# A change to a kernel

A Trainium2 kernel in raw Bass. Each change is traced through the code before it is run; then its result is given, and at the end why.

## The inputs

From the reference program:

~~~python
D_MODEL = 2048
BATCH = 1
SEQ = 512
DEPTH = 1
HEAD_DIM = 128
NSA_HEADS = 8
NSA_KV_GROUPS = 2
NSA_HPG = NSA_HEADS // NSA_KV_GROUPS
FOX_HEADS = 8
CMP_BLOCK = 32
CMP_STRIDE = 16
SLC_BLOCK = 64
SLC_TOPK = 16
WINDOW = 512
Q_BLOCK = 128
REL_BUCKETS = 32
REL_MAX_DIST = 128
D_FF = 5632
CONV_WIDTH = 3
EPS = 1e-6
NEG_INF = -1e30
FORCED_SCORE = 1e4
NSA_Q_DIM = NSA_HEADS * HEAD_DIM
NSA_KV_DIM = NSA_KV_GROUPS * HEAD_DIM
FOX_DIM = FOX_HEADS * HEAD_DIM
IN_SPLITS = (NSA_Q_DIM, NSA_KV_DIM, NSA_KV_DIM, NSA_KV_DIM, NSA_KV_DIM, NSA_KV_DIM, NSA_KV_DIM,
             3 * NSA_HEADS, FOX_DIM, FOX_DIM, FOX_DIM, FOX_HEADS, D_MODEL, D_MODEL)
D_IN = NSA_Q_DIM + 6 * NSA_KV_DIM + 3 * NSA_HEADS + 3 * FOX_DIM + FOX_HEADS + 2 * D_MODEL
kernel_name = "nsa_fox_gated_hybrid_block"
_drawn_inputs = setup_inputs
def setup_inputs(seed: int = 0) -> dict:
    key = jax.random.key(seed)
    ks = jax.random.split(key, 24)
    f32 = jnp.float32
    def w(k, shape, fan_in):
        return jax.random.normal(k, shape, f32) * fan_in ** -0.5
    def gain(k, shape):
        return 1.0 + 0.02 * jax.random.normal(k, shape, f32)
    return {
        "x": jax.random.normal(ks[0], (BATCH, SEQ, D_MODEL), f32),
        "attn_norm_g": gain(ks[1], (DEPTH, D_MODEL)),
        "w_in": w(ks[2], (DEPTH, D_MODEL, D_IN), D_MODEL),
        "cmp_pos_k": 0.1 * jax.random.normal(ks[3], (DEPTH, CMP_BLOCK, HEAD_DIM), f32),
        "cmp_w1_k": w(ks[4], (DEPTH, CMP_BLOCK * HEAD_DIM, HEAD_DIM), CMP_BLOCK * HEAD_DIM),
        "cmp_w2_k": w(ks[5], (DEPTH, HEAD_DIM, HEAD_DIM), HEAD_DIM),
        "cmp_pos_v": 0.1 * jax.random.normal(ks[6], (DEPTH, CMP_BLOCK, HEAD_DIM), f32),
        "cmp_w1_v": w(ks[7], (DEPTH, CMP_BLOCK * HEAD_DIM, HEAD_DIM), CMP_BLOCK * HEAD_DIM),
        "cmp_w2_v": w(ks[8], (DEPTH, HEAD_DIM, HEAD_DIM), HEAD_DIM),
        "rel_bias_table": 0.5 * jax.random.normal(ks[9], (REL_BUCKETS, NSA_HEADS), f32),
        "fox_forget_bias": 3.0 + 0.5 * jax.random.normal(ks[10], (DEPTH, FOX_HEADS), f32),
        "w_branch_nsa": w(ks[11], (DEPTH, NSA_Q_DIM, D_MODEL), NSA_Q_DIM),
        "w_branch_fox": w(ks[12], (DEPTH, FOX_DIM, D_MODEL), FOX_DIM),
        "w_out": w(ks[13], (DEPTH, D_MODEL, D_MODEL), D_MODEL),
        "ffn_norm_g": gain(ks[14], (DEPTH, D_MODEL)),
        "w_up": w(ks[15], (DEPTH, D_MODEL, 2 * D_FF), D_MODEL),
        "conv_w": w(ks[16], (DEPTH, CONV_WIDTH, D_FF), CONV_WIDTH),
        "conv_b": 0.02 * jax.random.normal(ks[17], (DEPTH, D_FF), f32),
        "w_down": w(ks[18], (DEPTH, D_FF, D_MODEL), D_FF),
        "final_norm_g": gain(ks[19], (D_MODEL,)),
    }
def setup_inputs(seed=0):
    import zlib
    import numpy as np
    out = dict(_drawn_inputs(seed))
    spreads = {}
    factors = {'attn_norm_g': 8.0,
     'cmp_pos_k': 8.0,
     'cmp_pos_v': 11.323,
     'ffn_norm_g': 3.572,
     'conv_b': 5.309,
     'final_norm_g': 8.491}
    for name, (base, spread) in spreads.items():
        noise = np.random.default_rng([zlib.crc32(name.encode()), seed]).standard_normal(out[name].shape)
        drawn = base * np.exp(spread * noise) if base else spread * noise
        out[name] = __import__('jax').numpy.asarray(drawn.astype(out[name].dtype))
    for name, factor in factors.items():
        out[name] = (out[name] * factor).astype(out[name].dtype)
    return out
~~~

## The kernel

This version passes the check below. Parts that the changes do not touch are left out, as marked.

~~~python
from contextlib import ExitStack
from collections import namedtuple
import concourse.bass as bass
from concourse import mybir
P = 128
SEQ, D_MODEL, D_FF = 512, 2048, 5632
HEADS, GROUPS = 8, 2
TOK = SEQ // P
KT = D_MODEL // P
CMP_BLOCK, CMP_STRIDE = 32, 16
N_CMP = SEQ // CMP_STRIDE - 1
CP = 32
# ... lines 13 to 18 left out
SCALE = float(P) ** -0.5
# ... lines 20 to 24 left out
S_KV = 0
S_KW = S_KV + 4
S_QN = S_KW + 12
# ... lines 28 to 40 left out
def slot(c, per=0, i=None):
    if i is None:
        return Slot(c, c // 2, c % 2)
    return Slot(i * per + c, i * (per // 2) + c // 2, c % 2)
class Chain:
    def __init__(self, eng, sem):
        self.eng, self.sem, self.base, self.k, self.per, self.i = eng, sem, 0, 0, 0, None
    def link(self, ins):
        self.k += 1
        ins.then_inc(self.sem, 1)
        at = self.base + self.k
        self.eng.wait_ge(self.sem, at if self.i is None else self.i * self.per + at)
    def enter(self, i, per):
        self.base, self.k, self.i, self.per = self.base + self.k, 0, i, per
# ... lines 55 to 57 left out
def build(nc, x, attn_norm_g, w_in, cmp_pos_k, cmp_w1_k, cmp_w2_k, cmp_pos_v, cmp_w1_v, cmp_w2_v,
# ... lines 59 to 63 left out
    KB = 1024
# ... lines 65 to 68 left out
    A_, M_, Y_ = 160 * KB, 112 * KB, 144 * KB
    h_hi = at("h_hi", 0, [P, KT, SEQ], F32R)
    h_lo = at("h_lo", 32 * KB, [P, KT, SEQ], F32R)
    w_raw = at("w_raw", 64 * KB, [P, 2, 2048])
    w_hi = at("w_hi", 80 * KB, [P, 2, 2048], F32R)
    w_lo = at("w_lo", 96 * KB, [P, 2, 2048], F32R)
# ... lines 75 to 77 left out
    q_n = at("q_n", M_ + 28 * KB, [P, SEQ])
# ... lines 79 to 111 left out
    q_f = at("q_f", A_, [P, SEQ])
# ... lines 113 to 123 left out
    a_hi = at("a_hi", M_, [P, 4, SEQ], F32R)
    a_lo = at("a_lo", M_ + 8 * KB, [P, 4, SEQ], F32R)
# ... lines 126 to 129 left out
    sq3 = at("sq3", M_ + 24 * KB, [P, 512])
# ... lines 131 to 140 left out
    fb = at("fb", Y_ + 15 * KB + 896, [HEADS, 1])
    tabx = at("tabx", Y_ + 15 * KB + 928, [33, 8])
    ss, mx, nmx, sm, rr = (st[:, 0:16], st[:, 16:28], st[:, 28:40], st[:, 40:52], st[:, 52:64])
    G_ATTN, G_FFN, C_B, C_W, C_POS = 0, 16, 32, [76, 120, 164], 208
    pb = [ctx.enter_context(nc.psum_tensor(f"bank{b}", [P, 512], F32)) for b in range(8)]
# ... lines 146 to 148 left out
    def sem(name):
        return ctx.enter_context(nc.semaphore(name))
# ... lines 151 to 156 stand in the diff
    ident_in, const_in = sem("ident_in"), sem("const_in")
    x_loaded = [sem(f"x_loaded{c}") for c in range(4)]
# ... lines 159 to 163 left out
        sem(n) for n in ("ss_done", "sqrt_in", "sqrt_out", "rep_ok", "rep_used", "rbc_ps", "rbc_ok"))
    wg_hi_ok, wg_ok, gl_ps, gl_ok, gt_ps, gates_ok, fz_ok, fe_ok, fcum_ok, c_out = (
        sem(n) for n in ("wg_hi_ok", "wg_ok", "gl_ps", "gl_ok", "gt_ps", "gates_ok", "fz_ok", "fe_ok", "fcum_ok", "c_out"))
# ... lines 167 to 170 left out
        sem(n) for n in ("gelu_ok", "kc_ps", "kc_ok", "g4_ok", "vc_ps", "vc_ok"))
    bn_loaded = [sem("bn_loaded0"), sem("bn_loaded1")]
    q_ready = sem("q_ready")
# ... lines 174 to 183 left out
    fproj = sem("fproj")
    fs_ready, fs_read, fmax_ready, fexp_done, fr_ready, fp_ready = (
        sem(n) for n in ("fs_ready", "fs_read", "fmax_ready", "fexp_done", "fr_ready", "fp_ready"))
    fv_ps, fv_ok, ft_ready, ft_act, ft_dve, fpv_done, fo_read = (
        sem(n) for n in ("fv_ps", "fv_ok", "ft_ready", "ft_act", "ft_dve", "fpv_done", "fo_read"))
    mh_ok, ml_ok = sem("mh_ok"), sem("ml_ok")
    xr_loaded, wo_done, x1_add, x1_put, x1t_ps, x1t_read = (
        sem(n) for n in ("xr_loaded", "wo_done", "x1_add", "x1_put", "x1t_ps", "x1t_read"))
# ... lines 192 to 194 left out
    v_read, ah_ok, a_ok = sem("v_read"), sem("ah_ok"), sem("a_ok")
    dn_done, dn_add = sem("dn_done"), sem("dn_add")
    gf_in, sq3_done, xg_ok, rs3_ok, o_act, o_dve, stored = (
        sem(n) for n in ("gf_in", "sq3_done", "xg_ok", "rs3_ok", "o_act", "o_dve", "stored"))
# ... lines 199 to 211 left out
    def hold(eng, on, value):
        eng.wait_ge(on, value)
        eng.sem_inc(waits_met["sp" if eng is nc.sync else "dve" if eng is nc.vector else "pool"], 1)
    block = ctx.enter_context(nc.Block())
    @block.sync
    def _(sp):
        def load(s, src, **view):
            hold(sp, w_ready, s.n + 1)
            sp.dma_start(w_raw[:, s.par, :].rearrange("p (k n) -> p k n", **view), src).then_inc(w_loaded[s.par], 16)
# ... lines 221 to 235 left out
        for kv in range(2):
            for q in range(2):
# ... lines 238 to 241 left out
                for half, done in ((0, w1_loaded), (1, w_loaded[s.par])):
                    sp.dma_start(w_raw[:, s.par, 1024 * half:1024 * half + 1024].rearrange("p (j n) -> p j n", n=P),
                                 w1[kv][q, :, half]).then_inc(done, 16)
# ... lines 245 to 293 left out
        last = S_FF + 12 * (CHUNKS - 1)
# ... lines 295 to 304 left out
    def _(pe):
        mm = nc.tensor.matmul
        pe.sem_inc(w_used, 2)
        def three(dst, l_hi, l_lo, r_hi, r_lo, first, final):
# ... lines 309 to 316 stand in the diff
                last = three(pb[bank][:], w_hi[:, s.par, w], w_lo[:, s.par, w], h_hi[:, k, :], h_lo[:, k, :],
# ... lines 318 to 323 stand in the diff
                if free is not None:
                    pe.wait_ge(*free(t))
                for k in range(4):
                    w = slice(k * 512, k * 512 + 512)
                    tk = slice(t * P, t * P + P)
                    last = three(pb[banks + t][:], a[:, k0 + k, tk], b[:, k0 + k, tk], w_hi[:, s.par, w],
                                 w_lo[:, s.par, w], first and k == 0, final and k == 3)
                if final and t < TOK - 1:
                    last.then_inc(done, 1)
            last.then_inc(w_used, 1)
# ... lines 334 to 340 left out
        def transpose_x(k):
            pe.wait_ge(x_loaded[k // 4], 16)
            if k >= 4:
                pe.wait_ge(xl_done, k - 3)
            for t in range(TOK):
                last = nc.tensor.transpose(pb[4 + k % 4][:, t * P:t * P + P], x_in[:, t, k * P:k * P + P], ident[:])
            last.then_inc(xt_ready, 1)
        for k in range(3):
            transpose_x(k)
        for k in range(KT + 8):
            if k + 3 < KT:
# ... lines 352 to 360 stand in the diff
                pe.wait_ge(cols_ok, 1)
                mm(pb[3][0:8, 0:512], tabx[:], onehot[:, 0:512], start=True, stop=True)
# ... lines 363 to 369 left out
        for k in range(KT):
            last = three(pb[2][0:NG, :], wg_hi[:, k, :], wg_lo[:, k, :], h_hi[:, k, :], h_lo[:, k, :], k == 0, k == KT - 1)
        last.then_inc(gl_ps, 1)
        for j in range(2):
            pe.wait_ge(kv_done, j + 1)
            slot_cols(slot(2 + j), j)
# ... lines 376 to 379 left out
        last.then_inc(gt_ps, 1)
        with pe.Fori(0, 2) as i:
# ... lines 382 to 388 stand in the diff
                    pe.wait_ge(xs_ok, i + 1)
                    pe.wait_ge(halves_ok, i + 1)
                wh, wl = (w[:, s.par, :].rearrange("p (h j n) -> p j h n", h=2, n=P) for w in (w_hi, w_lo))
                for j in range(8):
                    last = three(pb[2][0:X_COLS, 0:2 * P].rearrange("p (h n) -> p h n", h=2), xs_hi[:, 8 * q + j, :], xs_lo[:, 8 * q + j, :],
                                 wh[:, j], wl[:, j], q == 0 and j == 0, q == 1 and j == 7)
                last.then_inc(w_used, 1)
# ... lines 396 to 402 left out
        for kv in range(2):
            for half in range(2):
# ... lines 405 to 411 stand in the diff
        pe.wait_ge(g4_ok, 1)
        pe.wait_ge(vt_ok, 4)
        for g in range(GROUPS):
# ... lines 415 to 420 stand in the diff
            b, c = S_PLACE[i]
            dst = pb[b][:, c:c + P * (i + 1)]
# ... lines 423 to 426 left out
        def transposes(js, bank, lt):
            for j in js:
                c = PT_COL[j] - PT_COL[js[0]]
                for i in range(j, TOK):
                    last = nc.tensor.transpose(pb[bank][:, c + (i - j) * P:c + (i - j) * P + P],
# ... lines 432 to 435 left out
        def nsa_step(s, g, filler):
            pe.wait_ge(q_ready, s + 1)
            pe.wait_ge(ns_read, s * 9 + 18)
            for i in range(TOK):
                last = mm(pb[g][:, CP * i:CP * i + CP], q_n[:, i * P:i * P + P], kc_fm[:, g * CP:g * CP + CP],
                          start=True, stop=True)
            last.then_inc(ns_ready, 1)
            for u, kind in enumerate((4, 8)):
                for k, i in enumerate(TILES):
# ... lines 445 to 459 stand in the diff
                    last = nc.tensor.transpose(pb[5][:, 256:384], p_cmp[:].rearrange("p t c -> p (t c)"), ident[:])
                last.then_inc(nt_ready, 1)
# ... lines 462 to 474 left out
        with pe.Fori(0, 3) as it:
            nsa_step(it * 2, 0, slot(S_QN + 1, 2, it))
            nsa_step(it * 2 + 1, 1, slot(S_QN + 2, 2, it))
        nsa_step(6, 0, slot(S_QN + 7))
        nsa_step(7, 1, slot(S_GA))
        def merge(base, which):
            def iteration(c, per, i, nth, pairs, more):
                for pair in range(2):
                    for j in range(1 - pair, 2):
                        pe.wait_ge(gate_read[which], nth + (2 * pair + j + 1))
                        slot_cols(slot(c + 3 * pair + j, per, i), j)
                    s = slot(c + 3 * pair + 2, per, i)
                    pe.wait_ge(w_ready, s.n + 3)
                    pe.wait_ge(y_ok, 2 * which + 2)
                    pe.wait_ge(br_read[which], pairs + (pair + 1))
                    for j in range(2):
                        for k in range(8):
                            w = slice(k * 2 * P + j * P, k * 2 * P + j * P + P)
                            last = three(pb[2 + j][:], w_hi[:, s.par, w], w_lo[:, s.par, w], y_hi[:, k, :], y_lo[:, k, :],
                                         k == 0, k == 7)
                    last.then_inc(w_used, 1)
                if more:
                    pe.wait_ge(gate_read[which], nth + 5)
                    slot_cols(slot(c + 6, per, i), 0)
            with pe.Fori(0, 3 if which else 4) as i:
                iteration(base, 6, i, i * 4, i * 2, True)
# ... lines 501 to 509 stand in the diff
        def fox_step(h, c, per, i, fill):
            pe.wait_ge(fproj, h * 3 + 4)
            for k, t in enumerate(TILES):
                pe.wait_ge(fs_read, h * 4 + (7 if k == 1 else 5 + k))
# ... lines 514 to 520 stand in the diff
                last = nc.tensor.transpose(pb[4][:, j * P:j * P + P], vf_fm[:, j * P:j * P + P], ident[:])
            last.then_inc(fv_ps, 1)
            pe.wait_ge(fp_ready, h + 1)
            pe.wait_ge(ft_act, h * 2 + 2)
# ... lines 525 to 530 stand in the diff
                fox_slot(slot(c + 1, per, i), h * 3 + 4, (c + 1) % 2)
            pe.wait_ge(fo_read, h + 1)
            pe.wait_ge(fv_ok, h + 2)
# ... lines 534 to 539 left out
            if fill > 1:
                fox_slot(slot(c + 2, per, i), h * 3 + 5, c % 2)
# ... lines 542 to 569 left out
        slot_cols(s0, 0, range(0, 8))
        x1_transposes(3)
        slot_cols(s0, 0, range(8, 12))
        for k in range(12, KT):
            pe.wait_ge(h3_lo, k - 11)
            slot_cols(s0, 0, [k])
        slot_cols(slot(S_U0 + 1), 1, range(0, 8))
# ... lines 577 to 580 left out
        slot_cols(slot(S_U0 + 1), 1, range(8, KT))
        for j in (2, 3):
            pe.wait_ge(up_read, j - 1)
            slot_cols(slot(S_U0 + j), j % 2)
        def v_slots(c, per, i, u_n):
            for j in range(4):
                if j < 2:
                    pe.wait_ge(up_read, u_n + (3 + j))
                else:
                    pe.wait_ge(v_read, u_n + (j - 1))
# ... lines 591 to 596 stand in the diff
        pe.wait_ge(x1_add, 16)
        with pe.Fori(0, CHUNKS - 1) as c:
            v_slots(S_FF, 12, c, c * 4)
            for j in range(4):
# ... lines 601 to 604 left out
                slot_cols(slot(S_FF + 4 + j, 12, c), j % 2)
# ... lines 606 to 610 left out
    def _(act):
        A = nc.scalar.activation
        own = Chain(act, act_own)
        def hi(s):
# ... lines 615 to 620 stand in the diff
        act.dma_start(rows[32:64, 2, :], cmp_pos_v[0]).then_inc(const_in, 16)
        act.wait_ge(cols_ok, 1)
# ... lines 623 to 630 stand in the diff
            A(sq_junk[:], x_in[:, t, :], ACT.Square, accum_out=ss[:, t:t + 1]).then_inc(ss_done, 1)
        act.wait_ge(sqrt_in, 1)
        A(ss[:, 8:12], ss[:, 4:8], ACT.Sqrt).then_inc(sqrt_out, 1)
        act.wait_ge(wg_loaded, 64)
        A(wg_hi[:], wg_raw[:], ACT.Copy).then_inc(wg_hi_ok, 1)
        act.wait_ge(r_ok, 1)
        act.dma_start(r_dram, r_sb[:]).then_inc(r_out, 16)
        hi(slot(2))
        act.wait_ge(r_out, 16)
        act.dma_start(e_dram.rearrange("(h p) c -> h p c", p=P),
                      bass.AP(tensor=r_dram.tensor, offset=P - 1, ap=[[R_LEN, HEADS], [-1, P], [1, SEQ]])).then_inc(e_out, 16)
        act.wait_ge(fz_ok, 1)
        own.link(A(fz[:, 1], fz[:, 2], ACT.Abs))
        own.link(A(fz[:, 1], fz[:, 1], ACT.Exp, scale=-1.0))
        A(fz[:, 1], fz[:, 1], ACT.Ln, bias=1.0).then_inc(fe_ok, 1)
# ... lines 646 to 652 stand in the diff
            hi(slot(S_KW + 1, 6, i))
            act.wait_ge(kv_done, i * 2 + 2)
            act.wait_ge(w_used, i * 6 + (S_KW - 1 + 3))
            for g in range(GROUPS):
                A(xs_hi[:, :, g * CP:g * CP + CP], strides(i, g), ACT.Copy)
            A(xs_hi[:, :, 2 * CP:X_COLS], positions(i), ACT.Copy).then_inc(xs_hi_ok, 1)
# ... lines 659 to 676 stand in the diff
                last = A(lt[:, cols_], lt[:, cols_], ACT.Exp, bias=nmx[:, c + i:c + i + 1], accum_out=sm[:, c + i:c + i + 1])
            return last
        def nsa_step(s, head, fill):
            hi(fill)
            act.wait_ge(cmp_shift, s + 1)
            A(p_cmp[:], p_cmp[:], ACT.Exp).then_inc(exp_done, 1)
# ... lines 683 to 686 left out
            for u in range(2):
                act.wait_ge(nt_ready, s * 6 + (3 * u + 1) + 6)
                act.wait_ge(npv_done, s * 2 + (u + 1))
                A(pt_n[:, 0:512], pb[5][:], ACT.Copy).then_inc(nt_act, 1)
                act.wait_ge(nt_ready, s * 6 + (3 * u + 3) + 6)
                n = 384 if u == 0 else 256
                A(pt_n[:, 1024:1024 + n], pb[5][:, 0:n], ACT.Copy).then_inc(nt_act, 1)
            act.wait_ge(npv_done, s * 2 + 3)
            A(y32[:, ds(head, 1), :].rearrange("p a n -> p (a n)"), pb[7][:], ACT.Copy).then_inc(no_read, 1)
        act.sem_inc(nt_act, 2)
        act.sem_inc(no_read, 1)
        with act.Fori(0, 3) as it:
            nsa_step(it * 2, it, slot(S_QN + 2, 2, it))
            nsa_step(it * 2 + 1, it + 4, slot(S_QN + 3, 2, it))
        nsa_step(6, 3, slot(S_QN + 8))
        nsa_step(7, 7, slot(S_GA + 1))
        def merge(base, which):
            def iteration(c, per, i, count, last):
                for pair in range(2):
                    for j in range(2):
                        act.wait_ge(gate_read[which], count + (2 * pair + j + 3))
                        A(gate_t[:, j, :], gate_t[:, j, :], ACT.Sigmoid).then_inc(sig_done[which], 1)
                        if pair or j:
                            hi(slot(c + 3 * pair + j + 2, per, i))
# ... lines 711 to 713 left out
                    hi(slot(c + 3 * pair + 4, per, i))
                if not last:
                    hi(slot(c + 8, per, i))
            hi(slot(base + 2))
            if which == 0:
                act.wait_ge(npv_done, 2 * HEADS + 1)
                act.wait_ge(no_read, HEADS + 1)
            else:
                act.wait_ge(fpv_done, HEADS + 1)
                act.wait_ge(fo_read, HEADS + 1)
            for q in range(2):
                A(y_hi[:, 4 * q:4 * q + 4, :], y32[:, 4 * q:4 * q + 4, :], ACT.Copy).then_inc(yh_ok, 1)
# ... lines 726 to 730 left out
        def merged_hi(q):
            act.wait_ge(br_read[1], 8 if q < 3 else 9)
            A(h_hi[:, 4 * q:4 * q + 4, :], m32[:, 4 * q:4 * q + 4, :], ACT.Copy).then_inc(mh_ok, 1)
        merge(S_GA, 0)
        act.sem_inc(ft_act, 2)
        act.sem_inc(fo_read, 1)
        act.sem_inc(fv_ok, 1)
        hi(slot(S_FOX + 3))
        def fox_step(h, c, per, i, fill):
# ... lines 740 to 744 left out
            A(vf_tm[:].rearrange("p j d -> p (j d)"), pb[4][:], ACT.Copy).then_inc(fv_ok, 1)
            act.wait_ge(ft_ready, h * 3 + 1)
            A(pt_f[:, 0:512], pb[5][:], ACT.Copy).then_inc(ft_act, 1)
            act.wait_ge(ft_ready, h * 3 + 3)
            A(pt_f[:, 1024:1280], pb[5][:, 0:256], ACT.Copy).then_inc(ft_act, 1)
# ... lines 750 to 753 left out
            A(y32[:, ds(h, 1), :].rearrange("p a n -> p (a n)"), pb[7][:], ACT.Copy).then_inc(fo_read, 1)
# ... lines 755 to 760 left out
        act.wait_ge(w_used, S_WO + 2)
        for c in range(4):
            act.dma_start(x1[:, :, 512 * c:512 * c + 512], x_t[:, :, 512 * c:512 * c + 512]).then_inc(xr_loaded, 16)
        def wo_out(g):
            for t in range(TOK):
                act.wait_ge(x1_add, g * 4 + (t + 1))
                own.link(A(sq2[:], x1_new[:, t, :], ACT.Square, accum_out=x1_ss(g, t)))
                A(x1[:, t, ds(g * 512, 512)], x1_new[:, t, :], ACT.Copy).then_inc(x1_put, 1)
# ... lines 769 to 776 left out
        act.sem_inc(x1t_read, 4)
        with act.Fori(0, 3) as g:
# ... lines 779 to 782 left out
            hi(slot(S_WO + 5, 4, g))
            wo_trans(g)
        own.leave(3)
        for sub in range(1, 4):
            hi(slot(S_WO + 12 + sub + 1))
            act.wait_ge(x1t_read, 16)
            A(h_hi[:, 4 * sub - 4:4 * sub, :], m32[:, 4 * sub - 4:4 * sub, :], ACT.Copy).then_inc(hh_ok, 1)
        wo_out(3)
        act.wait_ge(w_used, S_U0 + 2)
        for k in range(4):
            act.wait_ge(x1t_ps, 12 + (k + 2))
            A(h_hi[:, 12 + k, :], pb[4 + k][:], ACT.Copy, scale=cols[:, G_FFN + 12 + k:G_FFN + 13 + k]).then_inc(h3_hi, 1)
        hi(slot(S_U0 + 1))
        act.wait_ge(sqrt_in, 2)
        A(nmx[:, 4:8], nmx[:, 0:4], ACT.Sqrt).then_inc(sqrt_out, 1)
        hi(slot(S_U0 + 2))
        def conv_tap(n, f, j):
            if not isinstance(n, int) or n >= 2:
                act.wait_ge(g_ok, n - 1)
            act.wait_ge(up_read, n + 1)
            A(conv_t[:, j % 2, :], u_pad[:, j % 2, 2:SEQ + 2], ACT.Identity, bias=cols[:, ds(f + C_B, 1)],
              scale=cols[:, ds(f + C_W[2], 1)]).then_inc(tap2, 1)
            act.wait_ge(tap0, n + 1)
            A(conv_t[:, j % 2, :], conv_t[:, j % 2, :], ACT.Gelu_apprx_tanh).then_inc(gelu2, 1)
        def hidden_hi(n, j):
            act.wait_ge(v_read, n + 1)
            A(a_hi[:, j, :], a_t[:, j % 2, :], ACT.Copy).then_inc(ah_ok, 1)
        for j in range(4):
            if j in (1, 2):
                hi(slot(S_U0 + j + 2))
            conv_tap(j, j, j)
        with act.Fori(0, CHUNKS - 1) as c:
            for j in range(4):
                hi(slot(S_FF + j + 1, 12, c))
                hidden_hi(c * 4 + j, j)
            for j in range(4):
                hi(slot(S_FF + 5 + j, 12, c))
                conv_tap(c * 4 + (4 + j), c * 4 + (4 + j), j)
            for j in range(4):
                hi(slot(S_FF + 9 + j, 12, c))
        tail = S_FF + 12 * (CHUNKS - 1)
        for j in range(4):
            hi(slot(tail + j + 1))
            hidden_hi(4 * (CHUNKS - 1) + j, j)
# ... lines 827 to 832 stand in the diff
            act.sem_inc(sq3_done, 1)
        act.wait_ge(sqrt_in, 3)
        A(nmx[:, 4:8], nmx[:, 0:4], ACT.Sqrt).then_inc(sqrt_out, 1)
        act.wait_ge(rs3_ok, 1)
        act.wait_ge(xg_ok, 3)
        for t in range(TOK):
            A(x1[:, t, 0:1536], x1[:, t, 0:1536], ACT.Copy, scale=rr[:, t:t + 1]).then_inc(o_act, 1)
    @block.vector
    def _(dve):
        V = nc.vector
        own = Chain(dve, dve_own)
        link = own.link
# ... lines 845 to 850 stand in the diff
            dve.wait_ge(sqrt_out, nth)
            link(V.reciprocal(t0, t0))
            link(V.tensor_tensor(t1, v, t0, ALU.mult))
            link(V.tensor_tensor(t1, t1, t0, ALU.mult))
            link(V.tensor_scalar(t1, t1, -0.5, 1.5, ALU.mult, ALU.add))
            link(V.tensor_tensor(dst, t0, t1, ALU.mult))
        link(V.memset(tabx[32:33, :], NEG))
        dve.sem_inc(w_ready, 2)
# ... lines 859 to 864 left out
        dve.wait_ge(cols_ok, 1)
        for k in range(KT):
# ... lines 867 to 874 stand in the diff
        V.tensor_copy(r_sb[:, 0:512], pb[3][0:8, 0:512])
        V.tensor_copy(r_sb[:, 512:R_LEN], pb[2][0:8, 0:P]).then_inc(r_ok, 1)
        dve.wait_ge(ss_done, TOK)
        rstd(ss[:, 0:4], ss[:, 4:8], ss[:, 8:12], ss[:, 12:16], rr[:, 0:4], 1)
# ... lines 879 to 882 left out
        V.tensor_tensor(wg_lo[:], wg_raw[:], wg_hi[:].bitcast(F32), ALU.subtract).then_inc(wg_ok, 1)
        lo(slot(2))
# ... lines 885 to 887 left out
        def kv_out(n, bank, after):
            dve.wait_ge(w_used, after + 3)
            V.tensor_tensor(kv_fm[:, ds(n, 1), :].rearrange("p a n -> p (a n)"), pb[bank][:], rbc[:], ALU.mult).then_inc(kv_done, 1)
# ... lines 891 to 895 left out
        V.tensor_scalar(fz[:, 2], gl[0:HEADS, :], fb[:], None, ALU.add).then_inc(fz_ok, 1)
        dve.wait_ge(fz_ok, 1)
        link(V.tensor_scalar(fz[:, 0], fz[:, 2], 0.0, None, ALU.min))
        dve.wait_ge(fe_ok, 1)
        link(V.tensor_tensor(fz[:, 2], fz[:, 1], fz[:, 0], ALU.subtract))
# ... lines 901 to 907 stand in the diff
            for q in range(2):
                for j in range(2):
                    lo(slot(S_KW + 3 * q + j + 1, 6, i))
                    if q == 0 and j == 0:
                        dve.wait_ge(xs_hi_ok, i + 1)
                        for g in range(GROUPS):
                            c = slice(g * CP, g * CP + CP)
# ... lines 915 to 926 stand in the diff
                last = V.tensor_copy(g4[:, g, t, t * CP:t * CP + CP], gv[:, g * CP:g * CP + CP])
        last.then_inc(g4_ok, 1)
        dve.wait_ge(vt_ok, 4)
        dve.wait_ge(vc_ps, 1)
# ... lines 931 to 936 stand in the diff
                V.tensor_tensor(dst, pb[bank][:], rbc[:], ALU.mult).then_inc(done, 1)
            else:
                V.scalar_tensor_tensor(dst, pb[bank][:], scale, rbc[:], ALU.mult, ALU.mult).then_inc(done, 1)
        q_out(q_n[:], 0, S_QN, q_ready, SCALE)
# ... lines 941 to 947 left out
        def nsa_step(s, g, it, bias_n_use, head, fill):
# ... lines 949 to 957 left out
            link(V.tensor_reduce(mx[:, 0:4], l_cmp[:], AX.X, ALU.max))
            link(V.tensor_scalar(nmx[:, 0:4], mx[:, 0:4], -1.0e20, -1.0, ALU.max, ALU.mult))
# ... lines 960 to 964 left out
            lo(fill)
            for u in range(3):
                c = slice(4 * u, 4 * u + 4)
                dve.wait_ge(exp_done, s * 3 + (u + 1))
                if u == 0:
                    link(V.tensor_reduce(sm[:, 0:4], p_cmp[:], AX.X, ALU.add))
                    link(V.tensor_scalar(sm[:, 0:4], sm[:, 0:4], 1.0e-30, None, ALU.max))
# ... lines 972 to 983 stand in the diff
            nsa_step(it * 2, 0, it, it, it, slot(S_QN + 2, 2, it))
            nsa_step(it * 2 + 1, 1, it, it, it + 4, slot(S_QN + 3, 2, it))
        own.leave(3)
        nsa_step(6, 0, 3, 3, 3, slot(S_QN + 8))
        nsa_step(7, 1, 3, 3, 7, slot(S_GA + 1))
        def merge(base, which):
            lo(slot(base + 2))
            for q in range(2):
                dve.wait_ge(yh_ok, 2 * which + q + 1)
                V.tensor_tensor(y_lo[:, 4 * q:4 * q + 4, :], y32[:, 4 * q:4 * q + 4, :], y_hi[:, 4 * q:4 * q + 4, :].bitcast(F32),
                                ALU.subtract).then_inc(y_ok, 1)
            def iteration(c, per, i, nth, pairs, last):
                for pair in range(2):
                    for j in range(2):
                        dve.wait_ge(w_used, slot(c + 3 * pair + j, per, i).n + 3)
                        V.tensor_tensor(gate_t[:, j, :], pb[j][:], rbc[:], ALU.mult).then_inc(gate_read[which], 1)
                        if pair or j:
                            lo(slot(c + 3 * pair + j + 2, per, i))
# ... lines 1002 to 1004 left out
                    dve.wait_ge(sig_done[which], nth + (2 * pair + 2))
                    dve.wait_ge(w_used, slot(c + 3 * pair + 2, per, i).n + 3)
                    for j in range(2):
                        dst = m32[:, ds(nth + (2 * pair + j), 1), :].rearrange("p a n -> p (a n)")
                        if which == 0:
                            r = V.tensor_tensor(dst, pb[2 + j][:], gate_t[:, j, :], ALU.mult)
                        else:
                            link(V.tensor_tensor(gate_t[:, j, :], pb[2 + j][:], gate_t[:, j, :], ALU.mult))
# ... lines 1013 to 1015 left out
                    lo(slot(c + 3 * pair + 4, per, i))
                if not last:
                    lo(slot(c + 8, per, i))
            with dve.Fori(0, 3 if which else 4) as i:
                own.enter(i, 4 if which else 0)
                iteration(base, 6, i, i * 4, i * 2, False)
            own.leave(3 if which else 4)
            if which:
                iteration(base + 18, 0, None, 12, 6, True)
        def merged_lo(q):
            dve.wait_ge(mh_ok, q + 1)
            V.tensor_tensor(h_lo[:, 4 * q:4 * q + 4, :], m32[:, 4 * q:4 * q + 4, :], h_hi[:, 4 * q:4 * q + 4, :].bitcast(F32),
                            ALU.subtract).then_inc(ml_ok, 1)
        merge(S_GA, 0)
        for j in range(3):
            if j == 2:
                lo(slot(S_FOX + 3))
            q_out((q_f, k_f, vf_fm)[j][:], j % 2, S_FOX + j, fproj, SCALE if j == 0 else None)
        def fox_step(h, b, use, c, per, i, fill):
            dve.wait_ge(bf_loaded[b], use * 16 + 16)
            logits(l_fox, lambda t: bias_f[:, b, 0:P * (t + 1)], 4, fs_ready, h * 4, fs_read)
            dve.wait_ge(fs_read, h * 4 + 12)
            V.tensor_scalar(nmx[:, 4:8], mx[:, 4:8], -1.0, None, ALU.mult).then_inc(fmax_ready, 1)
# ... lines 1039 to 1050 stand in the diff
                q_out(vf_fm[:], c % 2, slot(c + 2, per, i).n, fproj, None)
        with dve.Fori(0, 3) as i:
# ... lines 1053 to 1058 left out
        def wo_add(g, after):
            for t in range(TOK):
                if t < TOK - 1:
                    dve.wait_ge(wo_done, g * 3 + (t + 1))
                else:
                    dve.wait_ge(w_used, after + 3)
# ... lines 1065 to 1069 left out
        with dve.Fori(0, 3) as g:
            for sub in range(1, 4):
                lo(slot(S_WO + sub + 1, 4, g))
            wo_add(g, slot(S_WO + 3, 4, g).n)
            lo(slot(S_WO + 5, 4, g))
        def h2_lo(q):
            dve.wait_ge(hh_ok, q + 1)
            V.tensor_tensor(h_lo[:, 4 * q:4 * q + 4, :], m32[:, 4 * q:4 * q + 4, :], h_hi[:, 4 * q:4 * q + 4, :].bitcast(F32),
                            ALU.subtract).then_inc(hl_ok, 1)
        for sub in range(1, 4):
            lo(slot(S_WO + 12 + sub + 1))
            h2_lo(sub - 1)
        wo_add(3, S_U0 - 1)
        for k in range(4):
            dve.wait_ge(h3_hi, k + 1)
            V.scalar_tensor_tensor(h_lo[:, 12 + k, :], pb[4 + k][:], cols[:, G_FFN + 12 + k:G_FFN + 13 + k],
                                   h_hi[:, 12 + k, :].bitcast(F32), ALU.mult, ALU.subtract).then_inc(h3_lo, 1)
        lo(slot(S_U0 + 1))
        dve.wait_ge(x1_put, 4 * TOK + 1)
        link(V.tensor_reduce(mx[:, 0:4], ss.rearrange("p (g t) -> p t g", t=TOK), AX.X, ALU.add))
# ... lines 1090 to 1097 left out
        dve.sem_inc(rbc2_ok, 1)
        def up_out(n, f, j, bank_slot):
            dve.wait_ge(w_used, bank_slot.n + 3)
# ... lines 1101 to 1107 left out
        def hidden(n, j, s, g_n):
            dve.wait_ge(w_used, s.n + 3)
# ... lines 1110 to 1112 left out
            V.tensor_tensor(a_lo[:, j, :], a_t[:, j % 2, :], a_hi[:, j, :].bitcast(F32), ALU.subtract).then_inc(a_ok, 1)
        def down_add(c, per, i, chunk, j):
            s = slot(c + j, per, i)
            for t in range(TOK):
                if t < TOK - 1:
                    dve.wait_ge(dn_done, chunk * 12 + (3 * j + t + 1))
                else:
                    dve.wait_ge(w_used, s.n + 3)
                d = x1[:, t, 512 * j:512 * j + 512]
                V.tensor_tensor(d, pb[2 + t][:], d, ALU.add).then_inc(dn_add, 1)
# ... lines 1123 to 1149 left out
        dve.sem_inc(rs3_ok, 1)
# ... lines 1151 to 1155 left out
    def _(pool):
# ... lines 1157 to 1160 left out
        pool.dma_start(wg_raw[:, :, 0:HEADS], win[:, :, COL_FL:COL_FL + HEADS]).then_inc(wg_loaded, 16)
        pool.dma_start(wg_raw[:, :, HEADS:NG], win[:, :, COL_GN:COL_GN + NG - HEADS]).then_inc(wg_loaded, 16)
        pool.dma_start(fb[:], fox_forget_bias.rearrange("a h -> h a")).then_inc(wg_loaded, 16)
        pool.dma_start(sel[:], c_sel).then_inc(wg_loaded, 16)
        for s_, n in ((ns_read, 18), (nt_ready, 6), (nt_dve, 1), (npv_done, 1), (gate_read[0], 2), (gate_read[1], 2),
                      (br_read[0], 1), (br_read[1], 1), (fproj, 2), (fs_read, 8), (ft_dve, 1), (fpv_done, 1),
                      (x1t_ps, 1), (x1_put, 1), (dn_add, 4), (halves_ok, 1)):
            pool.sem_inc(s_, n)
# ... lines 1169 to 1217 left out
    for half in range(2):
# ... lines 1219 to 1240 left out
~~~

## The check

Each version is built for the chip and then run in the instruction-level simulator with its race detector on. The run must end, and the outputs must be finite and agree with the reference within bounds. A version can fail by a data race, a semaphore race, a deadlock, NaN or inf, wrong values, a read of memory that it has not written, or a refusal by the build. The simulator fills memory that was never written with NaN and refuses most reads of bytes that still belong to an earlier tile.

## Change 1, to the kernel above

~~~diff
--- before.py
+++ after.py
@@ -151,6 +151,7 @@
     w_loaded = [sem("w_loaded0"), sem("w_loaded1")]
     w1_loaded = sem("w1_loaded")
     w_hi_done = sem("w_hi_done")
+    part_hi, part_ready = sem("part_hi"), sem("part_ready")
     w_ready = sem("w_ready")
     w_used = sem("w_used")
     dve_own, act_own = sem("dve_own"), sem("act_own")
@@ -309,8 +310,8 @@
             mm(dst, l_hi, r_hi, start=first, stop=False)
             mm(dst, l_hi, r_lo, start=False, stop=False)
             return mm(dst, l_lo, r_hi, start=False, stop=final)
-        def slot_cols(s, bank, ks=range(KT)):
-            if ks[0] == 0:
+        def slot_cols(s, bank, ks=range(KT), wait=True):
+            if ks[0] == 0 and wait:
                 pe.wait_ge(w_ready, s.n + 3)
             for k in ks:
                 w = slice(k * P, k * P + P)
@@ -318,6 +319,10 @@
                              k == 0, k == KT - 1)
             if ks[-1] == KT - 1:
                 last.then_inc(w_used, 1)
+        def slot_parts(s, bank, nth, parts=range(4)):
+            for part in parts:
+                pe.wait_ge(part_ready, nth * 4 + (part + 1))
+                slot_cols(s, bank, range(4 * part, 4 * part + 4), False)
         def slot_tokens(s, banks, k0, n_k, a, b, first, final, done, free=None):
             pe.wait_ge(w_ready, s.n + 3)
             for t in range(TOK):
@@ -352,9 +357,11 @@
                 transpose_x(k + 3)
             if k < KT:
                 pe.wait_ge(xl_done, k + 1)
-                slot_cols(slot(0), 0, [k])
+                pe.wait_ge(part_ready, k // 4 + 1)
+                slot_cols(slot(0), 0, [k], False)
             if k >= 8:
-                slot_cols(slot(1), 1, [k - 8])
+                pe.wait_ge(part_ready, 4 + (k - 8) // 4 + 1)
+                slot_cols(slot(1), 1, [k - 8], False)
             if k == 12:
                 pe.wait_ge(misc_in, 48)
                 pe.wait_ge(dve_own, 1)
@@ -382,7 +389,11 @@
             for q in range(2):
                 for j in range(2):
                     pe.wait_ge(kv_done, i * 4 + (3 + 2 * q + j))
-                    slot_cols(slot(S_KW + 3 * q + j, 6, i), j)
+                    s = slot(S_KW + 3 * q + j, 6, i)
+                    if j == 0:
+                        slot_parts(s, j, i * 2 + (2 + q))
+                    else:
+                        slot_cols(s, j)
                 s = slot(S_KW + 3 * q + 2, 6, i)
                 pe.wait_ge(w_ready, s.n + 3)
                 if q == 0:
@@ -405,7 +416,7 @@
                 last = mm(pb[3][:, kv * 64:kv * 64 + 64], halves[:, kv, half * P:half * P + P], sel[:, half, :],
                           start=half == 0, stop=half == 1)
         last.then_inc(blk_ps, 1)
-        slot_cols(slot(S_QN), 0)
+        slot_parts(slot(S_QN), 0, 6, range(2))
         pe.wait_ge(gelu_ok, 1)
         pe.wait_ge(w2_in, 32)
         mm(pb[2][:, 0:64], w2_sb[:, 0, :], gk[:], start=True, stop=True).then_inc(kc_ps, 1)
@@ -415,6 +426,7 @@
             for t in range(TOK):
                 last = mm(pb[5 + g][:, t * P:t * P + P], g4[:, g, t, :], w2_sb[:, 1, :], start=True, stop=True)
         last.then_inc(vc_ps, 1)
+        slot_parts(slot(S_QN), 0, 6, range(2, 4))
         pe.wait_ge(kc_ok, 1)
         pe.wait_ge(vc_ok, 1)
         def scores(i, q, k, bias_mm):
@@ -445,15 +457,17 @@
                     if u == 1:
                         pe.wait_ge(ns_read, s * 9 + (18 + 2 + max(k, 2) if k else 18 + 2))
                     scores(i, q_n, kv_fm[:, kind + g, :], False).then_inc(ns_ready, 1)
-            if filler is not None:
-                slot_cols(filler, 1 - g)
+            slot_cols(filler, 1 - g, range(0, 13))
             for u in range(2):
                 lt = (l_slc, l_win)[u]
                 pe.wait_ge(p_ready, s * 3 + (2 if u == 0 else 3))
                 pe.wait_ge(nt_act, s * 4 + (2 * u + 2))
+                if u == 1:
+                    slot_cols(filler, 1 - g, [14])
                 transposes([0], 5, lt).then_inc(nt_ready, 1)
                 pe.wait_ge(nt_dve, s * 2 + (u + 1))
                 transposes([1, 3], 6, lt).then_inc(nt_ready, 1)
+                slot_cols(filler, 1 - g, [13 + 2 * u])
                 pe.wait_ge(nt_act, s * 4 + (2 * u + 3))
                 last = transposes([2], 5, lt)
                 if u == 0:
@@ -501,9 +515,10 @@
             if which:
                 iteration(base + 18, 0, None, 12, 6, False)
         merge(S_GA, 0)
-        def fox_slot(s, m, bank):
-            pe.wait_ge(fproj, m + 1)
-            slot_cols(s, bank)
+        def fox_slot(s, m, bank, ks=range(KT)):
+            if ks[0] == 0:
+                pe.wait_ge(fproj, m + 1)
+            slot_cols(s, bank, ks)
         pe.wait_ge(gate_read[0], 18)
         for j in range(1, 3):
             fox_slot(slot(S_FOX + j), j, j % 2)
@@ -514,7 +529,7 @@
                 if k == 3:
                     pe.wait_ge(fv_ok, h + 1)
                 scores(t, q_f, k_f, True).then_inc(fs_ready, 1)
-            fox_slot(slot(c, per, i), h * 3 + 3, c % 2)
+            fox_slot(slot(c, per, i), h * 3 + 3, c % 2, range(0, KT - 1))
             pe.wait_ge(fproj, h * 3 + 5)
             pe.wait_ge(fs_read, h * 4 + 12)
             for j in range(TOK):
@@ -525,6 +540,7 @@
             transposes([0], 5, l_fox).then_inc(ft_ready, 1)
             pe.wait_ge(ft_dve, h + 1)
             transposes([1, 3], 6, l_fox).then_inc(ft_ready, 1)
+            fox_slot(slot(c, per, i), h * 3 + 3, c % 2, [KT - 1])
             pe.wait_ge(ft_act, h * 2 + 3)
             transposes([2], 5, l_fox).then_inc(ft_ready, 1)
             if fill > 1:
@@ -591,6 +607,18 @@
                 slot_cols(slot(c + j, per, i), j % 2)
         def down_slots(c, per, i, chunk):
             for j in range(4):
+                if j == 0 and i is None:
+                    s = slot(c)
+                    pe.wait_ge(w_ready, s.n + 3)
+                    pe.wait_ge(dn_add, chunk * 16 + 4)
+                    for k in range(4):
+                        pe.wait_ge(a_ok, chunk * 4 + k + 1)
+                        for t in range(TOK):
+                            last = three(pb[2 + t][:], a_hi[:, k, t * P:t * P + P], a_lo[:, k, t * P:t * P + P],
+                                         w_hi[:, s.par, k * 512:k * 512 + 512], w_lo[:, s.par, k * 512:k * 512 + 512], k == 0, k == 3)
+                            if k == 3:
+                                last.then_inc(dn_done if t < TOK - 1 else w_used, 1)
+                    continue
                 if j == 0:
                     pe.wait_ge(a_ok, chunk * 4 + 4)
                 slot_tokens(slot(c + j, per, i), 2, 0, 4, a_hi, a_lo, True, True, dn_done, lambda t: (dn_add, chunk * 16 + (4 * j + t + 1)))
@@ -615,6 +643,15 @@
             act.wait_ge(w_loaded[s.par], s.half * 16 + 16)
             act.wait_ge(w_used, s.n + 1)
             A(w_hi[:, s.par, :], w_raw[:, s.par, :], ACT.Copy).then_inc(w_hi_done, 1)
+        def hi_parts(s, parts=range(4)):
+            if parts[0] == 0:
+                act.wait_ge(w_loaded[s.par], s.half * 16 + 16)
+                act.wait_ge(w_used, s.n + 1)
+            for q in parts:
+                c = slice(512 * q, 512 * q + 512)
+                A(w_hi[:, s.par, c], w_raw[:, s.par, c], ACT.Copy).then_inc(part_hi, 1)
+            if parts[-1] == 3:
+                act.sem_inc(w_hi_done, 1)
         act.dma_start(rows[76:120, 0, :], conv_w[0, 0].rearrange("(a b) -> a b", b=P)).then_inc(const_in, 16)
         act.dma_start(rows[0:88, 1, :], conv_w[0, 1:3].rearrange("c (a b) -> (c a) b", b=P)).then_inc(const_in, 16)
         act.dma_start(rows[0:32, 2, :], cmp_pos_k[0]).then_inc(const_in, 16)
@@ -623,8 +660,10 @@
         for k in range(KT):
             act.wait_ge(xt_ready, k + 1)
             A(h_hi[:, k, :], pb[4 + k % 4][:], ACT.Copy, scale=cols[:, G_ATTN + k:G_ATTN + k + 1]).then_inc(xh_done, 1)
-            if k in (2, 8):
-                hi(slot(k // 8))
+            if k < 4:
+                hi_parts(slot(0), [k])
+            elif k in (5, 7, 9, 11):
+                hi_parts(slot(1), [(k - 5) // 2])
         for t in range(TOK):
             if t:
                 act.wait_ge(ss_done, t)
@@ -646,7 +685,7 @@
         hi(slot(3))
         act.wait_ge(fcum_ok, 1)
         act.dma_start(c_dram, cum_f[:]).then_inc(c_out, 16)
-        hi(slot(S_KW))
+        hi_parts(slot(S_KW))
         act.wait_ge(gt_ps, 1)
         A(gates[:], pb[3][:, 0:TOK * NG].rearrange("p (t n) -> p t n", n=NG)[:, :, HEADS:NG], ACT.Sigmoid).then_inc(gates_ok, 1)
         with act.Fori(0, 2) as i:
@@ -659,18 +698,18 @@
             for j in range(2, 7):
                 if j in (2, 5):
                     act.wait_ge(w1_loaded, i * 32 + (16 if j == 2 else 32))
-                hi(slot(S_KW + j, 6, i))
+                (hi_parts if j % 3 == 0 else hi)(slot(S_KW + j, 6, i))
         act.dma_start(w2_sb[:, 0, :], cmp_w2_k[0]).then_inc(w2_in, 16)
         act.dma_start(w2_sb[:, 1, :], cmp_w2_v[0]).then_inc(w2_in, 16)
         act.wait_ge(blk_ps, 1)
         A(gv[:], pb[3][:, 64:128], ACT.Gelu_apprx_tanh)
         A(gk[:], pb[3][:, 0:64], ACT.Gelu_apprx_tanh).then_inc(gelu_ok, 1)
-        hi(slot(S_QN + 1))
         for v in range(4):
             act.wait_ge(vt_ps, v + 1)
             A(v_tm[:, v].rearrange("p j d -> p (j d)"), pb[4 + v][:], ACT.Copy).then_inc(vt_ok, 1)
         act.wait_ge(kc_ps, 1)
         A(kc_fm[:], pb[2][:, 0:64], ACT.Copy).then_inc(kc_ok, 1)
+        hi(slot(S_QN + 1))
         def exps(lt, c):
             for i in TILES:
                 cols_ = slice(L_COL[i], L_COL[i] + P * (i + 1))
@@ -827,6 +866,8 @@
         for j in range(4):
             if j < 3:
                 hi(slot(tail + 5 + j))
+            if j == 3:
+                A(sq3[:, 0:4], ss[:, 0:4], ACT.Sqrt)
             for t in range(TOK):
                 act.wait_ge(dn_add, 16 * (CHUNKS - 1) + 4 * j + t + 1 + 4)
                 own.link(A(sq3[:], x1[:, t, 512 * j:512 * j + 512], ACT.Square, accum_out=ss[:, 4 * j + t:4 * j + t + 1]))
@@ -845,6 +886,14 @@
         def lo(s):
             dve.wait_ge(w_hi_done, s.n + 1)
             V.tensor_tensor(w_lo[:, s.par, :], w_raw[:, s.par, :], w_hi[:, s.par, :].bitcast(F32), ALU.subtract).then_inc(w_ready, 1)
+        def lo_parts(s, nth, parts=range(4)):
+            for q in parts:
+                dve.wait_ge(part_hi, nth * 4 + (q + 1))
+                c = slice(512 * q, 512 * q + 512)
+                V.tensor_tensor(w_lo[:, s.par, c], w_raw[:, s.par, c], w_hi[:, s.par, c].bitcast(F32), ALU.subtract).then_inc(part_ready, 1)
+            if parts[-1] == 3:
+                dve.wait_ge(part_ready, nth * 4 + 4)
+                dve.sem_inc(w_ready, 1)
         def rstd(total, v, t0, t1, dst, nth):
             V.tensor_scalar(v, total, 1.0 / D_MODEL, EPS, ALU.mult, ALU.add).then_inc(sqrt_in, 1)
             dve.wait_ge(sqrt_in, nth)
@@ -867,8 +916,10 @@
             dve.wait_ge(xh_done, k + 1)
             V.scalar_tensor_tensor(h_lo[:, k, :], pb[4 + k % 4][:], cols[:, G_ATTN + k:G_ATTN + k + 1],
                                    h_hi[:, k, :].bitcast(F32), ALU.mult, ALU.subtract).then_inc(xl_done, 1)
-            if k in (2, 8):
-                lo(slot(k // 8))
+            if k < 4:
+                lo_parts(slot(0), 0, [k])
+            elif k in (5, 7, 9, 11):
+                lo_parts(slot(1), 1, [(k - 5) // 2])
         dve.wait_ge(misc_in, 48)
         V.tensor_copy(tri_b[:], tri32[:])
         dve.wait_ge(r_ps, 1)
@@ -901,7 +952,7 @@
         V.tensor_tensor_scan(cum_f[:], ones_f[:], fz[:, 2], 0.0, ALU.mult, ALU.add).then_inc(fcum_ok, 1)
         lo(slot(3))
         kv_out(2, 0, 2)
-        lo(slot(S_KW))
+        lo_parts(slot(S_KW), 2)
         kv_out(3, 1, 3)
         V.memset(g4[:], 0.0)
         with dve.Fori(0, 2) as i:
@@ -915,12 +966,12 @@
                             V.tensor_tensor(xs_lo[:, :, c], strides(i, g), xs_hi[:, :, c].bitcast(F32), ALU.subtract)
                         c = slice(2 * CP, X_COLS)
                         V.tensor_tensor(xs_lo[:, :, c], positions(i), xs_hi[:, :, c].bitcast(F32), ALU.subtract).then_inc(xs_ok, 1)
+                    if j == 1:
+                        lo_parts(slot(S_KW + 3 * q + 3, 6, i), i * 2 + (3 + q))
                     kv_out(i * 4 + (4 + 2 * q + j), j, slot(S_KW + 3 * q + j, 6, i).n)
-                lo(slot(S_KW + 3 * q + 3, 6, i))
             dve.wait_ge(w_used, i * 6 + (S_KW + 5 + 3))
             V.tensor_copy(halves[:, ds(i, 1), :].rearrange("p a n -> p (a n)"), pb[2][0:X_COLS, 0:2 * P]).then_inc(halves_ok, 1)
         dve.wait_ge(c_out, 16)
-        lo(slot(S_QN + 1))
         dve.wait_ge(gelu_ok, 1)
         for g in range(GROUPS):
             for t in range(TOK):
@@ -931,6 +982,7 @@
         for g in range(GROUPS):
             last = V.tensor_copy(vc4[:, g].rearrange("p t d -> p (t d)"), pb[5 + g][:])
         last.then_inc(vc_ok, 1)
+        lo(slot(S_QN + 1))
         def q_out(dst, bank, after, done, scale):
             dve.wait_ge(w_used, after + 3)
             if scale is None:
@@ -972,12 +1024,12 @@
                 link(V.reciprocal(rr[:, c], sm[:, c]))
                 V.tensor_tensor(rr[:, c], rr[:, c], gates[:, :, ds(head * 3 + u, 1)].rearrange("p t a -> p (t a)"),
                                 ALU.mult).then_inc(r_ready, 1)
-            if not isinstance(s, int) or s < HEADS - 1:
-                q_out(q_n[:], 1 - g, fill.n - 1, q_ready, SCALE)
             for u in range(2):
                 dve.wait_ge(nt_ready, s * 6 + (3 * u + 2) + 6)
                 dve.wait_ge(npv_done, s * 2 + (u + 1))
                 V.tensor_copy(pt_n[:, 512:1024], pb[6][:]).then_inc(nt_dve, 1)
+            if not isinstance(s, int) or s < HEADS - 1:
+                q_out(q_n[:], 1 - g, fill.n - 1, q_ready, SCALE)
         dve.wait_ge(gates_ok, 1)
         with dve.Fori(0, 3) as it:
             own.enter(it, 14)
@@ -1039,12 +1091,11 @@
             lo(slot(c + 1, per, i))
             dve.wait_ge(fexp_done, h + 1)
             V.reciprocal(rr[:, 4:8], sm[:, 4:8]).then_inc(fr_ready, 1)
-            if fill > 1:
-                q_out(q_f[:], c % 2, slot(c, per, i).n, fproj, SCALE)
             dve.wait_ge(ft_ready, h * 3 + 2)
             dve.wait_ge(fpv_done, h + 1)
             V.tensor_copy(pt_f[:, 512:1024], pb[6][:]).then_inc(ft_dve, 1)
             if fill > 1:
+                q_out(q_f[:], c % 2, slot(c, per, i).n, fproj, SCALE)
                 lo(slot(c + 2, per, i))
                 q_out(k_f[:], (c + 1) % 2, slot(c + 1, per, i).n, fproj, None)
                 lo(slot(c + 3, per, i))
~~~

### Trace

1. The hunks in order.
- New semaphores `part_hi`, `part_ready`.
- PE `slot_cols` gets `wait`; new `slot_parts` waits on `part_ready` and runs four k-tiles per part.
- PE prologue: slots 0 and 1 gated by parts (banks 0, 1).
- PE kv loop: j == 0 slots by parts. `S_QN` split in two around the `pb[2]`, `pb[5+g]` matmuls.
- PE `nsa_step`: filler split as 0-12, 13, 14, 15. Fox: slot split as 0-14 and 15.
- PE `down_slots`: last chunk, j == 0, k outermost over banks 2-5.
- ACT `hi_parts`: four copies with `part_hi`, then `act.sem_inc(w_hi_done, 1)`. Used for slots 0, 1, `S_KW`, and j = 3, 6. `hi(S_QN+1)` moves later.
- ACT tail: an added `Sqrt` from `ss[:, 0:4]` to `sq3[:, 0:4]`.
- DVE `lo_parts`, its uses, `lo(S_QN+1)` later, `q_out` later in NSA and Fox.

2. Do the part numbers agree? `S_KW` = 4 and `S_QN` = 16. DVE uses nth 0, 1 for slots 0, 1; nth 2 for slot 4; then `i * 2 + (3 + q)` for `S_KW + 3q + 3 + 6i`: slots 7, 10, 13, 16 get 3, 4, 5, 6. PE uses `i * 2 + (2 + q)` for slots 4, 7, 10, 13: 2, 3, 4, 5, then 6 for slot 16. ACT's `j % 3 == 0` over 2..6 picks j = 3, 6: slots 7, 10, 13, 16. They agree.

3. Prologue. PE k = 0 needs `part_ready` 1, from DVE after its k = 0; k = 4 needs 2, k = 12 needs 4, k = 15 needs 4. Slot 1 at k = 8 needs 5 (DVE k = 5), k = 12 needs 6, k = 20 needs 8 (DVE k = 11). ACT needs `xt_ready` only, and three transposes are issued before the loop. A part holds 512 columns, which is four k-tiles of 128. No cycle appears.

4. Can `lo_parts` before `kv_out` of j = 1 deadlock? For i = 0, q = 0 it prepares slot 7. ACT waits `w_used` >= 8, so slot 5 must be used. PE slot 5 waits `kv_done` >= 4, which `kv_out(3, ...)` gives before the loop, and `w_ready` 8, which the j = 0 `lo` gives. At q = 1, slot 10 needs slot 8, whose wait is `kv_done` 6, given by kv_out(5). At i = 1, q = 1, slot 16 needs slot 14, whose wait is 10, given by kv_out(9). It closes.

5. `S_QN`: `slot_parts` covers parts 0-1, then 2-3, in bank 0. Between them go writes to banks 2, 5 and 6, so bank 0's accumulation stays open undisturbed. The `S_QN+1` conversion needs `w_used` 18, meaning slot 15 used, which precedes these lines. Moving it behind `kc_ok` and `vc_ok` makes no cycle: those need only PE work that does not need slot 17.

6. NSA filler. Order is 0-12; u = 0 gives 13; u = 1 gives 14 and then `13 + 2 * u` = 15. Only 15 increments `w_used`. The printed writes between go to banks 5 and 6, while the filler is in `1 - g`. DVE's `nt_dve` copies now precede `q_out`; PE reaches k = 15 after waiting on those earlier `nt_dve` counts, and `q_out` waits for `w_used` afterwards. `q_n` is overwritten only after the filler's last matmul, behind all scores reading it. PE matmuls complete in program order by the Trainium skill's TensorE page. The removed `None` test is harmless, as all four calls pass a slot. Lines 462-474 are left out.

7. Fox. PE issues k = 15 after `transposes([1, 3], 6, ...)`, which needs `ft_dve` h + 1, given by the previous step or the credit. DVE copies bank 6, increments `ft_dve`, then waits for `w_used` in `q_out`. No cycle. ACT lines 740-744 are left out.

8. Down tail. With the loop over 10 chunks, chunk 10 waits `dn_add` >= 164 = 4 credits + 160 adds, so all four banks are free. k = 0 starts each bank and k = 3 stops it; t = 0..2 give `dn_done` and t = 3 gives `w_used`. The counts match `down_add`: three and one. `a_ok` 41..44 guard each `a_hi`/`a_lo` tile.

9. Does `act.sem_inc(w_hi_done, 1)` vouch for completion? In `lo_parts` there is `dve.wait_ge(part_ready, nth * 4 + 4)` before `dve.sem_inc(w_ready, 1)`. ACT has no such wait. A part slot itself is guarded by `part_hi`. The neighbour is less clear: `lo(slot(3))` waits `w_hi_done` >= 4. Slots 0-2 give 3; the fourth may come from slot 3's copy or from slot 4's `sem_inc`. ACT's waits before the latter are `fcum_ok`, the load of slot 4 (needs slot 2 ready) and `w_used` 5 (slot 2 used). None proves slot 3's copy complete. The PSUM page of the Trainium skill says an increment on a sequencer instruction is not a completion signal. In practice four part copies are dispatched in between, and how `sem_inc` lowers is not printed, so this is a possible fault.

10. ACT tail. The lines are, in order at j == 3:
`A(sq3[:, 0:4], ss[:, 0:4], ACT.Sqrt)`, then `act.wait_ge(dn_add, ...)`, then `own.link(A(sq3[:], ..., ACT.Square, accum_out=...))`.
Is the read of `ss[:, 0:4]` safe? Those columns were written at j = 0 under `own.link`, so yes. Column writes at j = 3 are 12..15, disjoint.

11. Is the write to `sq3[:, 0:4]` ordered with the Square's write of `sq3[:]`? The Sqrt carries no `then_inc` and no link. The following wait, `dn_add` 160 + 12 + 0 + 5 = 177, is met by DVE's add for j = 3, t = 0, which depends on PE and not on this Sqrt. Nothing establishes Sqrt's completion before the Square. The other writers of that scratch are all linked; likewise `sq_junk` is rewritten only after `act.wait_ge(ss_done, t)`, although its accumulator columns differ. `exps` accumulates into different columns back to back without a link, so the accumulator is not what those waits protect; the rewritten scratch is. The ScalarE queue is strict FIFO, but issue order there is not stated to be completion order for memory, and the vector page tells of same-engine hazards without a semaphore, a ScalarE one included. This write-after-write is unordered on every schedule, even though the junk values do not matter.

12. Ranking. The `sq3` overlap is certain in the code: two ACT writes to the same bytes with no semaphore between them. The `w_hi_done` increment is met earlier but depends on how the increment is dispatched. Values, space and deadlock show no fault in the printed lines. The forecast is a data race on `sq3`, with a semaphore race on `w_hi_done` second; a pass remains possible if same-engine rewrites count as ordered.

Verdict before the run: it fails with a data race (chance of passing: 35 in 100).

### Result

The version failed with a semaphore race.

~~~text
SemaphoreRace: Activation (I-5738) increments semaphore 103:w_hi_done from 4 to 5 and is not ordered after DVE (I-7080)'s wait for it >= 4, which can be met by Activation (I-5729) (incremented it to 4) and also by this update: on hardware the wait may pass after either.
~~~

## Trying a fix

Step 9 found it: I-5738, the increment of `w_hi_done` from 4 to 5, is slot 4's `sem_inc`; I-5729 is slot 3's copy; I-7080 is `lo(slot(3))`. The increment must follow all earlier counts. Step 11's unawaited `sq3` Sqrt needs the same care.

~~~diff
--- before.py
+++ after.py
@@ -652,4 +652,6 @@
                 A(w_hi[:, s.par, c], w_raw[:, s.par, c], ACT.Copy).then_inc(part_hi, 1)
             if parts[-1] == 3:
+                if not isinstance(s.n, int) or s.n > 0:
+                    act.wait_ge(w_hi_done, s.n)
                 act.sem_inc(w_hi_done, 1)
         act.dma_start(rows[76:120, 0, :], conv_w[0, 0].rearrange("(a b) -> a b", b=P)).then_inc(const_in, 16)
@@ -868,5 +870,5 @@
                 hi(slot(tail + 5 + j))
             if j == 3:
-                A(sq3[:, 0:4], ss[:, 0:4], ACT.Sqrt)
+                own.link(A(sq3[:, 0:4], ss[:, 0:4], ACT.Sqrt))
             for t in range(TOK):
                 act.wait_ge(dn_add, 16 * (CHUNKS - 1) + 4 * j + t + 1 + 4)
~~~

ACT converts the slots in order, one count each, so `w_hi_done` reaches `s.n` without help from another engine. The wait puts slot 4's increment after slot 3's counted one, and likewise for slots 7, 10, 13 and 16. The `sq3` link adds one `act_own` count in the unrolled tail, where the chain tracks it. DVE already waits on `part_ready` before its own increment. The remaining risk is a hidden race near left-out lines; a pass is likelier. Chance of passing: 80 in 100.

The patched version passed the check.

The pass confirms that waiting for `w_hi_done` to reach `s.n` removes the semaphore race; the patched version was not run on a chip. The wait cures the fault and keeps every part copy. It gives up only that ACT runs on past the increment before the previous slot's copy has finished. The `sq3` link was not tested alone, so the pass does not show that it was needed. "The increment must follow all earlier counts" is stricter than the rule: ordered after the wait in `lo(slot(3))`, it would have been safe too.

## Why change 1 failed

The deciding rule rests on the PSUM page of the Trainium skill: an increment on a sequencer instruction, with no wait or drain before it that covers the engine's earlier work, is not a completion signal for that work. The page puts semaphore operations in that class.

Before the change, `w_hi_done` rose only on ACT's copies in the printed lines, and those counts come in the order of its FIFO queue.

By that rule a chip could be harmed: slot 3's copy and the four part copies need only be dispatched, not finished, before the bare `sem_inc`. The count can then reach 4 without slot 3's copy, and `lo(slot(3))` can read a `w_hi` that is still being written. The increment was ordered neither after that wait nor after slot 3's counted increment.

The trace in hindsight. Step 9 found the fault, then softened it with "In practice four part copies are dispatched in between" and "this is a possible fault". Timing orders nothing: the page it cited already says that such an increment can fire while earlier work is in flight. `lo_parts`, which waits for `part_ready` before its own `sem_inc`, showed the order that was missing on ACT.

Step 12 ranked the `sq3` overlap first, as "certain", and the verdict named a data race, which the run did not report. That Sqrt stands at the kernel's tail, far behind slot 4, and the first run reported only the semaphore race. Whether two unlinked ACT writes to `sq3` would be reported is not settled, since the patched version links the Sqrt as well. Step 12's "depends on how the increment is dispatched" left the choice on an assumption. Step 3's "ACT needs `xt_ready` only" is false: `hi_parts` also waits for `w_loaded` and `w_used`, though the loads and PE's `pe.sem_inc(w_used, 2)` meet those waits for slots 0 and 1. The counts in steps 2 and 3 hold on recount.

To carry over. When an increment moves from a compute instruction to a bare `sem_inc` on a counting semaphore, check each wait that earlier counts should meet: the bare increment must be ordered after that wait, or after the increments that the wait counts. If the code shows neither, forecast a semaphore race.
